# A change to a kernel

A Trainium2 kernel in raw Bass. Each change is traced through the code before it is run; then its result is given, and at the end why.

## The inputs

From the reference program:

~~~python
D_MODEL = 1024
BATCH = 1
SEQ = 1024
DEPTH = 2
DEC_BATCH = 8
DEC_SEQ = 16
PAST_LEN = 1024
CHUNK = 64
A_HEADS = 8
A_KV_HEADS = 2
A_GROUP = A_HEADS // A_KV_HEADS
HEAD_DIM = 64
A_Q = A_HEADS * HEAD_DIM
A_KV = A_KV_HEADS * HEAD_DIM
WINDOW = 128
WIN_CHUNKS = WINDOW // CHUNK
ROPE_DIM = HEAD_DIM // 4
ROPE_THETA = 500000.0
CONV_CH = D_MODEL // 2
CONV_W = 31
M_HEADS = 4
M_WIDTH = D_MODEL
M_DIM = M_WIDTH // M_HEADS
QK_CONV_W = 4
D_FF = 4 * D_MODEL
EVEN_IN = A_Q + 2 * A_KV + 2 * CONV_CH
EVEN_MIX = A_Q + CONV_CH
ODD_IN = 4 * M_WIDTH + 2 * M_HEADS
N_EVEN = (DEPTH + 1) // 2
N_ODD = DEPTH // 2
EPS = 1e-6
kernel_name = 'hybrid_streaming_swa_conformer_mlstm_step'
~~~

The reference program's inputs, by name, type and shape:

~~~text
x_prompt: float32 [1, 1024, 1024]
x_sample: float32 [8, 16, 1024]
cache_swa_k: float32 [1, 8, 128, 2, 64]
cache_swa_v: float32 [1, 8, 128, 2, 64]
state_conv: float32 [1, 8, 30, 512]
state_qk_conv: float32 [1, 8, 3, 2048]
state_mlstm_C: float32 [1, 8, 4, 256, 256]
state_mlstm_n: float32 [1, 8, 4, 256]
state_mlstm_m: float32 [1, 8, 4]
norm_mix_g: float32 [2, 1024]
norm_ffn_g: float32 [2, 1024]
norm_out_g: float32 [1024]
w_in_even: float32 [1, 1024, 1792]
attn_sink: float32 [1, 8]
conv_w: float32 [1, 31, 512]
conv_b: float32 [1, 512]
conv_ln_g: float32 [1, 512]
conv_ln_b: float32 [1, 512]
w_out_even: float32 [1, 1024, 1024]
w_in_odd: float32 [1, 1024, 4104]
qk_conv_w: float32 [1, 4, 2048]
qk_conv_b: float32 [1, 2048]
gate_b_i: float32 [1, 4]
gate_b_f: float32 [1, 4]
mlstm_norm_g: float32 [1, 1024]
w_out_odd: float32 [1, 1024, 1024]
w_ff1: float32 [2, 1024, 4096]
w_ff2: float32 [2, 4096, 1024]
~~~

## The kernel

This version passes the check below. Parts that the changes do not touch are left out, as marked.

~~~python
import concourse.bass as bass
from concourse import mybir
from contextlib import ExitStack
F32 = mybir.dt.float32
F32R = mybir.dt.float32r
ALU = mybir.AluOpType
ACT = mybir.ActivationFunctionType
AX = mybir.AxisListType.X
P = 128
D = 1024
KT = D // P
TP = 1024
NB, TB = 8, 16
T = TP + NB * TB
# ... lines 15 to 22 left out
SK = WIN + TB
# ... lines 24 to 27 left out
SLOT_IN = [2, 4, 3, 5]
# ... lines 29 to 34 left out
MD = 256
MA = MD + 1
LC = 128
NLC = TP // LC
QW = 4
QH = QW - 1
# ... lines 41 to 46 stand in the diff
U_OUT1 = U_HEAD + MH * 8
U_FF1 = U_OUT1 + 8
N_UNITS = U_FF1 + FC * 8
B_IN0, B_OUT0, B_FF0 = 0, 14, 22
B_GATE = B_FF0 + FC * 12
B_HEAD = B_GATE + 1
B_OUT1 = B_HEAD + MH * 8
B_FF1 = B_OUT1 + 8
B_END = B_FF1 + FC * 12
# ... lines 56 to 59 left out
C_LG = C_CB + CT
# ... lines 61 to 68 left out
NCOL = C_MH + MH * 16
K_ID, K_ONE, K_PERM, K_CAUS, K_BLK = range(5)
NK = 5
H_W, H_B, H_G, H_SEL = 0, 16, 20, 22
NH = H_SEL + P
NCS = 4
CS_USES = NB // NCS
SEQ = list(range(NLC - 1)) + [NLC, NLC - 1]
STREAMS = [[b] for b in range(NLC - 2)] + [[NLC - 2, NLC - 1], [], []]
# ... lines 78 to 84 stand in the diff
GATE_TO_EXP, GATE_ROWS = 20, 21
LOW = 6 * EXT + T
HIGH = (NLC + 1) * MA + 2 * QEXT + 2 * NB * P + 2 * MA + NCS * 2 * MA
def build(nc, t):
    es = ExitStack()
    with es:
        def sb(name, shape, dt=F32):
            return es.enter_context(nc.sbuf_tensor(name, shape, dt))
        def sem(name):
            return es.enter_context(nc.semaphore(name))
        cols = sb("cols", [P, NCOL])
        mats = sb("mats", [P, NK, P])
        head_par = sb("head_par", [P, NH])
        w_raw = sb("w_raw", [P, 2, D])
        w_hi = sb("w_hi", [P, 2, D], F32R)
        w_lo = sb("w_lo", [P, 2, D], F32R)
        a_hi = sb("a_hi", [P, KT, T], F32R)
        with nc.sbuf_tensor("a_lo", [P, KT, T], F32R) as a_lo:
            pass
        back = sb("back", [P, KT, T])
        low = sb("low", [P, LOW])
        rbc = sb("rbc", [P, T])
        mid = sb("mid", [P, 6784])
        with nc.sbuf_tensor("h_hi", [P, FK, T], F32R) as h_hi, nc.sbuf_tensor("h_lo", [P, FK, T], F32R) as h_lo:
            pass
        high = sb("high", [P, HIGH])
        psum = es.enter_context(nc.psum_tensor("psum", [P, 8, 512], F32))
        ident = mats[:, K_ID, :]
        ones = mats[:, K_ONE, :]
# ... lines 114 to 130 left out
        sq = take(T)
# ... lines 132 to 141 left out
        cos, sin, za, zs = take(T), take(T), take(T), take(T)
# ... lines 143 to 154 left out
        take = carve(low)
        mq, mk, mo, mv = take(2, T), take(2, T), take(2, T), take(2, T)
        ks = take(MD)
        take = carve(high)
        vaug = take(NLC + 1, MA)
        qext = take(2, QEXT)
# ... lines 161 to 167 stand in the diff
        mix = take(2, T)
        mneg = take(T)
        rows = mix[:, 0, :]
        eM = take(2, P)
        sT = take(2, P)
        tB = take(2, MA + 1)
# ... lines 174 to 180 stand in the diff
        wcb = take(MH, 16)
        wch = take(16)
        mend = take(16)
        ws8 = take(NB)
        sm = take(2, 8)
        wd = take(MH * 16)
        junk = take(MD)
        Q_INT, Q_WS, Q_G, Q_EM = range(4)
        cols_in, mats_in, cs_tab_in, cache_in, hist_in = [sem(n) for n in (
# ... lines 190 to 206 stand in the diff
                "hi", "mixed")]
        spilled, gates_act, gate_rows, g_out = sem("spilled"), sem("gates_act"), sem("gate_rows"), sem("gate_out")
        par_in, head_set, qconv, qsilu, osig, vtr, vcp = [sem("m_" + n) for n in (
            "par_in", "head_set", "conv", "silu", "ogate", "vtr", "vcopied")]
        qh_in = [sem(f"m_hist_in{i}") for i in range(4)]
        qh_out = [sem(f"m_hist_out{i}") for i in range(4)]
        es_done, e_done, st_done, intra_done, kw_done, ab_done, tb_done, num_done, c_done, cu_done, dn_done, ss_done, \
            sc_own, sc_done, hn_done, ht_done, mix_done = [sem("m_" + n) for n in (
                "scores", "decay", "gated", "intra", "kw", "numer", "inter_scaled", "num", "delta", "state", "den",
# ... lines 216 to 228 stand in the diff
        AX_R2 = AX_R1 + NT
        AX_GT = AX_R2 + NT
        AX_WC = AX_GT + 3
        AX_R3 = AX_WC + 1
        AX_R4 = AX_R3 + NT
# ... lines 234 to 265 left out
        def gain(m, k):
            return cols[:, C_G + KT * m + k:C_G + KT * m + k + 1]
# ... lines 268 to 272 left out
        def _(sp):
            def load(u, s, split):
                if split is not None:
                    sp.wait_ge(w_split, split)
                sp.dma_start(w_raw[:, s, :], t["wall"][u]).then_inc(w_in[s], 16)
# ... lines 278 to 280 left out
                for s in range(2):
                    load(2 * i + s, s, 2 * i + (s - 1))
            load(N_UNITS - 1, 0, N_UNITS - 2)
        @block.gpsimd
        def _(pool):
            def split(s, loads, units, used):
# ... lines 287 to 293 stand in the diff
                nc.gpsimd.tensor_tensor(w_lo[:, s, :], w_raw[:, s, :], w_hi[:, s, :].bitcast(F32), ALU.subtract)\
                    .then_inc(w_split, 1)
            def single(u, used):
                split(u % 2, u // 2 + 1, u + 1, used)
            def ff(u0, b0):
                before = [-1, 0] + FF_BLOCKS[:6]
                with pool.Fori(0, FC) as c:
                    for j in range(8):
                        u = u0 + j
                        split(u % 2, 4 * c + (u // 2 + 1), 8 * c + (u + 1), 12 * c + (b0 + before[j]))
            product_p = vc.rearrange("p b k -> p (b k)")
            product_s = kwm[:, 0, 0:NB * TB]
            def tap(n):
                j, r = POOL_TAPS[n]
                src, dst = ext[:, SLOT_IN[j], :], ext[:, j, :]
                sdst = sample(dst[:, TP:T], 0, TB)
                ssrc = src[:, HIST + TP:EXT].rearrange("p (b w) -> p b w", w=HIST + TB)[:, :, r:r + TB]
                w = cols[:, C_CW + CW * j + r:C_CW + CW * j + r + 1]
                if n == 0:
                    pool.wait_ge(cols_in, 16)
                    pool.wait_ge(pads, 1)
                    pool.wait_ge(hist_in, 16 * CT)
                    pool.wait_ge(ext_done, j + 1)
                    cb = cols[:, C_CB + j:C_CB + j + 1]
                    nc.gpsimd.tensor_scalar(dst[:, 0:TP], src[:, 0:TP], w, cb, ALU.mult, ALU.add)\
# ... lines 319 to 321 left out
                if n == CW:
                    pool.wait_ge(conv_done, 2 * (DVE_TAPS[3] + T3))
                m = 4 * n - 2
                parts = [(dst[:, 0:TP], src[:, r:r + TP], product_p),
# ... lines 326 to 342 left out
            pool.dma_start(vc[:, :, :], t["vcache"]).then_inc(vc_in, 16)
# ... lines 344 to 349 left out
            ff(U_FF0, B_FF0)
# ... lines 351 to 356 left out
            def head(h, last):
# ... lines 358 to 362 left out
                for p in range(NLC + 1):
                    s = p % 2
                    pool.wait_ge(ss_done, 9 * h + (p + 1))
                    nc.gpsimd.tensor_tensor(sm[:, s, 4:5], sm[:, s, 3:4], cols[:, C_POW:C_POW + 1], ALU.add)\
                        .then_inc(sc_own, 1)
                    pool.wait_ge(sc_own, 18 * h + (2 * p + 1))
                    nc.gpsimd.tensor_tensor(sm[:, s, 5:6], sm[:, s, 4:5], cols[:, C_POW + 1:C_POW + 2], ALU.pow)\
                        .then_inc(sc_own, 1)
# ... lines 371 to 376 stand in the diff
                        head_unit(p + 3)
            with pool.Fori(0, MH - 1) as h:
                head(h, False)
            head(MH - 1, True)
            with pool.Fori(0, 3) as i:
                for s in range(2):
# ... lines 383 to 388 stand in the diff
            tr = nc.tensor.transpose
            def passes(s, k, kk, b, hi, lo, first, last):
                z = 3 * (b % 2)
                n = 0
                for w, a in ((w_hi, hi), (w_hi, lo), (w_lo, hi)):
                    for i in range(NT):
                        r = mm(psum[:, z + i, 0:TN], w[:, s, k * P:(k + 1) * P], a[:, kk, tok(i)],
                               start=first and n == 0, stop=last and n == 2)
                    n += 1
                return r
            def unit(s, units, b, free, ready=None):
                pe.wait_ge(w_split, units)
                if free is not None:
                    pe.wait_ge(evicted, free)
                for k in range(KT):
                    if ready is not None:
                        ready(k)
                    r = passes(s, k, k, b, a_hi, a_lo, k == 0, k == KT - 1)
                r.then_inc(block_done, 1)
# ... lines 408 to 419 left out
            def token_sums(n, m):
                pe.wait_ge(ssq_done, KT * (m + 1))
                for i in range(NT):
                    aux(n + i, [(0, TN, (ones, ssq[:, tok(i)], True, True))])
            def split_ready(base, sums=None):
                def ready(k):
                    if sums and k == KT - 2:
                        token_sums(*sums)
                    pe.wait_ge(lo_done, base + k + 1)
                return ready
            def ff(u0, b0, base, sums):
                unit(u0 % 2, u0 + 1, b0, b0 - 1, split_ready(base, sums))
                def chunk(c):
                    for j in range(1, FK):
                        u, b = u0 + j, b0 + j
                        unit(u % 2, 8 * c + (u + 1), b, 12 * c + (b - 1))
                    for j in range(4):
                        u = u0 + FK + j
                        pe.wait_ge(w_split, 8 * c + (u + 1))
                        for o in range(2):
                            b = b0 + FK + 2 * j + o
                            pe.wait_ge(evicted, 12 * c + (b - 1))
                            for k in range(FK):
                                if j == 0 and o == 0:
                                    pe.wait_ge(h_done, FK * c + (FK * FC * (b0 > B_GATE) + k + 1 + ONE))
                                r = passes(u % 2, FK * o + k, k, b, h_hi, h_lo, k == 0, k == FK - 1)
                            r.then_inc(block_done, 1)
                with pe.Fori(0, FC - 1) as c:
                    chunk(c)
                    unit(u0 % 2, 8 * c + (u0 + 9), b0, 12 * c + (b0 + 11))
                chunk(FC - 1)
            pe.wait_ge(mats_in, 16)
            unit(0, 1, 0, None, split_ready(0))
            token_sums(AX_R0, 0)
            unit(1, 2, 1, None)
            with pe.Fori(1, 5) as i:
                for s in range(2):
                    unit(s, 2 * i + (s + 1), s, 2 * i + (s - 1))
            def rope(n, b, src):
                pe.wait_ge(evicted, b + 1)
                for i in range(NT):
                    aux(n + i, [(0, TN, (mats[:, K_PERM, :], src[:, tok(i)], True, True))])
            unit(0, 11, 10, 9)
# ... lines 463 to 469 left out
            for j in range(1, 4):
                unit((10 + j) % 2, 11 + j, 10 + j, 9 + j)
# ... lines 472 to 477 left out
            def scores(c, p):
# ... lines 479 to 481 left out
                if is_sample(c):
# ... lines 483 to 485 left out
                    pe.wait_ge(kc_done, 1)
# ... lines 487 to 496 left out
            def flip(c, p):
# ... lines 498 to 503 left out
                pe.sem_inc(pe_step, 1)
# ... lines 505 to 513 left out
            def weigh(c, p):
# ... lines 515 to 520 left out
                pe.sem_inc(pe_step, 1)
# ... lines 522 to 537 left out
            def layer_norm(n):
                if n == 2 * NCH + 1:
                    pe.wait_ge(conv_done, 2 * (DVE_TAPS[3] + T3))
                    pe.wait_ge(pool_conv, POOL_STEPS)
                    pe.wait_ge(ptb_done, 2 * NCH - 4)
                for g in {1: (0, 1), 3: (2,), 5: (3,), 6: (4,), 7: (5,)}.get(n - 2 * NCH, ()):
# ... lines 544 to 546 left out
                    if g >= NT:
                        pe.wait_ge(ln_sq, i + 1)
# ... lines 549 to 564 left out
            def normed_conv(k):
                if k == CT:
                    pe.wait_ge(ln_lo, NT)
# ... lines 568 to 582 left out
            pe.wait_ge(aux_read, AX_R3)
            def head(h, last):
# ... lines 585 to 605 left out
                def piece(m):
# ... lines 607 to 610 left out
                    if i == 0:
                        pe.wait_ge(w_split, 8 * h + (U_HEAD + j + 1))
# ... lines 613 to 616 left out
                    for k in range(KT):
                        for q, (w, a) in enumerate(((w_hi, a_hi), (w_hi, a_lo), (w_lo, a_hi))):
# ... lines 619 to 621 left out
                def scores(p):
# ... lines 623 to 627 left out
                    mm(psum[:, s, 0:P], head_par[0:MH, H_SEL:H_SEL + P], mneg[0:MH, q], start=True, stop=False)
                    mm(psum[:, s, 0:P], ident, mats[:, K_CAUS if c < NLC else K_BLK, :], start=False, stop=True)
# ... lines 630 to 643 left out
                def stream(b, c, first):
                    s = b % NCS
                    pe.wait_ge(cs_in[s], 16 * CS_USES * h + 16 * (b // NCS + 1))
                    for k in range(2):
                        r = mm(psum[:, STREAM_BANK, 0:MA], qx[:, k, b, :], csl[:, s, MA * k:MA * (k + 1)],
# ... lines 649 to 651 left out
                    pe.wait_ge(kwm_done, 8 * h + (b + 1))
                    if first:
                        pe.wait_ge(cu_done, 9 * h + (c + 2))
                    else:
                        pe.wait_ge(csu_done, 8 * h + (b + ONE))
                    for k in range(2):
                        r = mm(psum[:, 4 + k, 0:MA], kwm[:, b % 2, P * k:P * k + P], vaug[:, NLC, :],
                               start=True, stop=True)
                    r.then_inc(csc_done, 1)
# ... lines 661 to 670 left out
                pe.wait_ge(qx_done, h + 1)
                pe.wait_ge(evicted, 8 * h + (B_HEAD + 7))
                for p in range(NLC + 1):
# ... lines 674 to 679 left out
                    if c < NLC:
# ... lines 681 to 687 left out
                        if c >= 1:
                            pe.wait_ge(csu_done, 8 * h + (min(c + (c == NLC - 1), NB) + ONE))
# ... lines 690 to 699 left out
                if not last:
                    pe.wait_ge(mix_done, 9 * h + (9 + ONE))
                    pe.wait_ge(csu_done, 8 * h + (8 + ONE))
                    b = B_HEAD + 10
                    unit((U_HEAD + 2) % 2, 8 * h + (U_HEAD + 11), b, 8 * h + (b - 1))
            with pe.Fori(0, MH - 1) as h:
                head(h, False)
            head(MH - 1, True)
            pe.wait_ge(mix_done, 9 * MH + ONE)
            pe.wait_ge(csu_done, 8 * MH + ONE)
            for j in range(8):
                u, b = U_OUT1 + j, B_OUT1 + j
                unit(u % 2, u + 1, b, b - 1, split_ready(3 * KT) if j == 0 else None)
            ff(U_FF1, B_FF1, 4 * KT, (AX_R3, 3))
            token_sums(AX_R4, 4)
        @block.vector
        def _(dve):
            V = nc.vector
            for counted in [h_done, mix_done, csu_done, mix_out, cp_out] + cs_out + qh_out:
                dve.sem_inc(counted, ONE)
            def rest(m, k, n, src=None, g=None):
                dve.wait_ge(hi_done, n)
                src = x[:, k, :] if src is None else src
                V.scalar_tensor_tensor(out=a_lo[:, k, :], in0=src, scalar=1.0 if m is None else gain(m, k),
                                       in1=a_hi[:, k, :].bitcast(F32), op0=ALU.mult, op1=ALU.subtract)\
                    .then_inc(lo_done, 1)
            def add_squares(m, k):
                n = KT * m + k
                dve.wait_ge(sq_done, n + 1)
                q = (sq, hid)[k % 2]
                if k == 0:
                    V.tensor_copy(ssq[:, :], q).then_inc(ssq_done, 1)
                else:
                    dve.wait_ge(ssq_done, n)
                    V.tensor_tensor(ssq[:, :], ssq[:, :], q, ALU.add).then_inc(ssq_done, 1)
            def token_scale(n, m):
                for i in range(NT):
                    dve.wait_ge(aux_done, n + i + 1)
                    V.tensor_scalar(rbc[:, tok(i)], psum[:, 6 + (n + i) % 2, 0:TN], 1.0 / D, EPS, ALU.mult, ALU.add)\
                        .then_inc(aux_read, 1)
                dve.wait_ge(aux_read, n + NT)
                V.reciprocal(rbc[:, :], rbc[:, :]).then_inc(rsum_done, 1)
                dve.wait_ge(rbc_done, m + 1)
            def project(b, dst):
                dve.wait_ge(block_done, b + 1)
                V.tensor_tensor(by3(dst), out3(b), by3(rbc[:, :]), ALU.mult).then_inc(evicted, 1)
# ... lines 746 to 750 left out
            def ff(b0, m, last):
                hb = FK * FC * (b0 > B_GATE)
                def up(c, j):
                    dve.wait_ge(block_done, 12 * c + (b0 + j + 1))
                    dve.wait_ge(h_done, FK * c + (hb + j + ONE))
                    V.scalar_tensor_tensor(out=by3(hid), in0=out3(b0 + j), scalar=0.0, in1=by3(rbc[:, :]),
                                           op0=ALU.max, op1=ALU.mult).then_inc(evicted, 1)
                    dve.wait_ge(hsq_done, FK * c + (hb + j + 1))
                    V.tensor_tensor(h_lo[:, j, :], hid, h_hi[:, j, :].bitcast(F32), ALU.subtract).then_inc(h_done, 1)
                with dve.Fori(0, FC - 1) as c:
                    for j in range(FK):
                        up(c, j)
                    for k in range(KT):
                        residual(b0 + FK + k, 12 * c + (b0 + FK + k + 1), k)
                for j in range(FK):
                    up(FC - 1, j)
                for k in range(KT):
                    residual(b0 + FK + k, 12 * (FC - 1) + (b0 + FK + k + 1), k)
                    if not last:
                        rest(m, k, (m if m < 3 else m + 1) * KT + k + 1)
                    add_squares(m, k)
            dve.wait_ge(cols_in, 16)
            dve.wait_ge(mats_in, 16)
            for k in range(KT):
                rest(0, k, k + 1)
                add_squares(0, k)
            V.memset(ext[:, 2:CT + 2, 0:HIST], 0.0).then_inc(pads, 1)
            token_scale(AX_R0, 0)
            def glu(j):
                project(2 * j, za)
                project(2 * j + 1, zs)
                dve.wait_ge(sig_done, j + 1)
                e = ext[:, SLOT_IN[j], :]
                V.tensor_tensor(e[:, HIST:HIST + TP], za[:, 0:TP], zs[:, 0:TP], ALU.mult)
                V.tensor_tensor(sample(e[:, HIST + TP:EXT], HIST, HIST + TB), sample(za[:, TP:T], 0, TB),
                                sample(zs[:, TP:T], 0, TB), ALU.mult).then_inc(ext_done, 1)
            def conv(j, first, last):
                src, dst = ext[:, SLOT_IN[j], :], ext[:, j, :]
                sdst = sample(dst[:, TP:T], 0, TB)
                ssrc = src[:, HIST + TP:EXT].rearrange("p (b w) -> p b w", w=HIST + TB)
                n = 2 * DVE_TAPS[j]
                if first == 0:
                    w = cols[:, C_CW + CW * j:C_CW + CW * j + 1]
                    cb = cols[:, C_CB + j:C_CB + j + 1]
                    dve.wait_ge(ext_done, j + 1)
                    dve.wait_ge(pads, 1)
                    dve.wait_ge(hist_in, 16 * CT)
                    if j > 0:
                        dve.wait_ge(conv_done, n)
                        dve.wait_ge(conv_out[SLOT_IN.index(j)], 32)
                    V.tensor_scalar(dst[:, 0:TP], src[:, 0:TP], w, cb, ALU.mult, ALU.add).then_inc(conv_done, 1)
                    V.tensor_scalar(sdst, ssrc[:, :, 0:TB], w, cb, ALU.mult, ALU.add).then_inc(conv_done, 1)
                    first = 1
                with dve.Fori(first, last) as r:
                    w = cols[:, bass.ds(r + (C_CW + CW * j), 1)]
                    dve.wait_ge(conv_done, 2 * r + (n - 1))
                    V.scalar_tensor_tensor(out=dst[:, 0:TP], in0=src[:, bass.ds(r, TP)], scalar=w,
                                           in1=dst[:, 0:TP], op0=ALU.mult, op1=ALU.add).then_inc(conv_done, 1)
                    dve.wait_ge(conv_done, 2 * r + n)
                    V.scalar_tensor_tensor(out=sdst, in0=ssrc[:, :, bass.ds(r, TB)], scalar=w,
                                           in1=sdst, op0=ALU.mult, op1=ALU.add).then_inc(conv_done, 1)
            def rope(n, dst, tile):
                for i in range(NT):
# ... lines 814 to 816 left out
                    V.tensor_tensor(dst[:, tok(i)], dst[:, tok(i)], cos[:, tok(i)], ALU.mult).then_inc(rope_done, 1)
                    dve.wait_ge(aux_read, n + i + 1)
                    dve.wait_ge(rope_done, 2 * (NT * tile + i) + 1)
                    V.tensor_tensor(dst[:, tok(i)], dst[:, tok(i)], za[:, tok(i)], ALU.add).then_inc(rope_done, 1)
# ... lines 821 to 841 left out
            dve.wait_ge(rope_done, 2 * NT)
            V.tensor_copy(kc[:, :, WIN:SK], sample(kT[:, TP:T], 0, TB)).then_inc(kc_done, 1)
# ... lines 844 to 862 left out
            def variance(i):
# ... lines 864 to 868 left out
                V.reciprocal(rows_v[:, tok(i)], rows_v[:, tok(i)]).then_inc(ln_v, 1)
            def scaled(i):
                dve.wait_ge(ln_rstd, i + 1)
                V.tensor_tensor(ext[:, 0:CT, tok(i)], ext[:, 0:CT, tok(i)],
                                rows_v[:, tok(i)].unsqueeze(1).to_broadcast([P, CT, TN]), ALU.mult)\
                    .then_inc(ln_scaled, 1)
            def conv_split(i):
                dve.wait_ge(ln_y, CT * (i + 1))
                V.tensor_scalar(a_hi[:, CT:2 * CT, tok(i)], ext[:, 0:CT, tok(i)], 1.0, None, ALU.mult)\
                    .then_inc(ln_hi, 1)
                dve.wait_ge(ln_hi, i + 1)
                V.tensor_tensor(a_lo[:, CT:2 * CT, tok(i)], ext[:, 0:CT, tok(i)],
                                a_hi[:, CT:2 * CT, tok(i)].bitcast(F32), ALU.subtract).then_inc(ln_lo, 1)
# ... lines 882 to 890 left out
            def maxima(c, p):
                n = 2 * c + p
                width, col = (1, 4) if is_sample(c) else (2, 2 * p)
                if is_sample(c):
                    src = psum[:, p, 0:SK].unsqueeze(1)
                else:
                    w = CH * (c + 1) if isinstance(c, int) and c < 2 else 3 * CH
                    src = psum[:, p, 0:384].rearrange("p (v k) -> p v k", v=2)[:, :, 0:w]
# ... lines 899 to 901 left out
                V.tensor_reduce(st[:, p, 0:width], src, AX, ALU.max).then_inc(stat_done, 1)
# ... lines 903 to 956 left out
            dve.wait_ge(rope_done, 2 * NT * 5)
            V.memset(qs[:, :, :, :], 0.0).then_inc(stat_done, 1)
            V.memset(obs[:, :, :], 0.0)
            V.tensor_scalar(nsink, cols[:, C_SINK:C_SINK + 5], -1.0, None, ALU.mult).then_inc(stat_done, 1)
# ... lines 961 to 995 left out
            V.tensor_tensor(by3(gz)[0:64], gsrc[0:64], by3(rbc[:, :])[0:64], ALU.mult).then_inc(evicted, 1)
# ... lines 997 to 1049 left out
            def head(h, last):
# ... lines 1051 to 1058 left out
                dve.wait_ge(cp_out, 16 * h + ONE)
                V.memset(cst[:, :, :], 0.0).then_inc(cu_done, 1)
                def qk_ext(j):
# ... lines 1062 to 1066 left out
                    V.tensor_tensor(e[:, QH:QH + 2 * TN].rearrange("p (a b) -> p a b", a=2), z[:, 0:2, :],
                                    by3(rbc[:, :])[:, 0:2, :], ALU.mult)
                    V.tensor_tensor(e[:, QH + 2 * TN:QH + TP], z[:, 2, 0:TP - 2 * TN], rbc[:, 2 * TN:TP], ALU.mult)
                    V.tensor_tensor(sample(e[:, QH + TP:QEXT], QH, QH + TB), sample(z[:, 2, TP - 2 * TN:TN], 0, TB),
                                    sample(rbc[:, TP:T], 0, TB), ALU.mult).then_inc(evicted, 1)
# ... lines 1072 to 1076 left out
                    for r in range(QW):
                        w = head_par[:, H_W + QW * i + r:H_W + QW * i + r + 1]
                        for part, (o, a) in enumerate((
                                (dst[:, 0:TP], e[:, r:r + TP]),
                                (sample(dst[:, TP:T], 0, TB), es_[:, :, r:r + TB]))):
                            if r == 0:
                                V.tensor_scalar(o, a, w, head_par[:, H_B + i:H_B + i + 1], ALU.mult, ALU.add)\
# ... lines 1084 to 1091 left out
                for b in range(NB):
                    r = V.tensor_copy(qx[:, :, b, TB * b:TB * (b + 1)], mq[:, :, TP + TB * b:TP + TB * (b + 1)])
                r.then_inc(qx_done, 1)
                dve.wait_ge(block_done, 8 * h + (B_HEAD + 7))
                V.tensor_tensor(by3(mo[:, 0, :]), out3(B_HEAD + 6), by3(rbc[:, :]), ALU.mult).then_inc(evicted, 1)
                dve.wait_ge(mix_out, 16 * h + ONE)
                def piece(m):
                    if last and m > 2:
# ... lines 1100 to 1108 left out
                    V.tensor_tensor(dst, psum[:, PIECE_BANK, 0:TN], rbc[:, tok(i)], ALU.mult)\
                        .then_inc(piece_out if i < 2 else evicted, 1)
                def gated(p):
# ... lines 1112 to 1115 left out
                    V.scalar_tensor_tensor(out=sT[:, s, :], in0=psum[:, s, P:2 * P], scalar=MD ** -0.5,
                                           in1=eM[:, s, :], op0=ALU.mult, op1=ALU.mult).then_inc(st_done, 1)
                def numerator(p):
# ... lines 1119 to 1123 left out
                    den = num[:, s, MD:MA]
# ... lines 1125 to 1131 left out
                def normed(p):
                    s = p % 2
                    dve.wait_ge(sc_done, 9 * h + (p + 1))
                    V.tensor_scalar(hn[:, s, :], num[:, s, 0:MD], sm[:, s, 6:7], 16.0, ALU.mult, ALU.mult)\
                        .then_inc(hn_done, 1)
                def gate_out(p):
# ... lines 1138 to 1141 left out
                    for k in range(2):
                        r = V.scalar_tensor_tensor(out=mix[:, k, q], in0=psum[:, 2 + k, HT:HT + P],
                                                   scalar=head_par[:, H_G + k:H_G + k + 1], in1=mo[:, k, q],
                                                   op0=ALU.mult, op1=ALU.mult)
                    r.then_inc(mix_done, 1)
                def updated(b):
                    s = b % NCS
                    dve.wait_ge(csc_done, 8 * h + (b + 1))
                    m = csl[:, s, :].rearrange("p (k e) -> p k e", k=2)
                    V.scalar_tensor_tensor(out=m, in0=m, scalar=wch[:, 8 + b:9 + b], in1=psum[:, 4:6, 0:MA],
                                           op0=ALU.mult, op1=ALU.add).then_inc(csu_done, 1)
                gated(0)
                for p in range(NLC + 1):
                    c = SEQ[p]
                    if p < NLC:
                        gated(p + 1)
                        piece(p)
                    if c < NLC:
                        dve.wait_ge(c_done, 8 * h + (c + 1))
                        V.scalar_tensor_tensor(out=cst[:, :, :], in0=cst[:, :, :], scalar=wch[:, c:c + 1],
                                               in1=psum[:, 4:6, 0:MA], op0=ALU.mult, op1=ALU.add).then_inc(cu_done, 1)
# ... lines 1163 to 1171 stand in the diff
                piece(NLC)
                gate_out(NLC)
            with dve.Fori(0, MH - 1) as h:
                head(h, False)
            head(MH - 1, True)
            for k in range(2):
                rest(None, KT - 2 + k, 4 * KT - 1 + k, src=mix[:, k, :])
            for k in range(KT):
                residual(B_OUT1 + k, B_OUT1 + k + 1, k, 48)
                if k < KT - 1:
                    add_squares(3, k)
            for k in range(KT):
                rest(3, k, 4 * KT + k + 1)
            add_squares(3, KT - 1)
# ... lines 1186 to 1192 stand in the diff
        def _(act):
            A = nc.scalar.activation
            dma = act.dma_start
            def high_part(m, k, src=None):
                src = x[:, k, :] if src is None else src
                A(a_hi[:, k, :], src, ACT.Copy, scale=1.0 if m is None else gain(m, k)).then_inc(hi_done, 1)
            def square(m, k):
                n = KT * m + k
                if n >= 2:
                    act.wait_ge(ssq_done, n - 1)
                A((sq, hid)[k % 2], x[:, k, :], ACT.Square).then_inc(sq_done, 1)
            def root(m):
                act.wait_ge(rsum_done, m + 1)
                A(rbc[:, :], rbc[:, :], ACT.Sqrt).then_inc(rbc_done, 1)
            def ff(b0, m, last):
                hb = FK * FC * (b0 > B_GATE)
                def up(c, j):
                    act.wait_ge(evicted, 12 * c + (b0 + j + 1))
                    A(h_hi[:, j, :], hid, ACT.Square)
                    A(hid, hid, ACT.Square).then_inc(hsq_done, 1)
                with act.Fori(0, FC) as c:
                    for j in range(FK):
                        up(c, j)
                for k in range(KT):
                    act.wait_ge(evicted, 12 * (FC - 1) + (b0 + FK + k + 1))
                    if not last:
                        high_part(m, k)
                    square(m, k)
                    if not last:
                        dma(t["x_spill"][k], x[:, k, :]).then_inc(spilled, 16)
            dma(cols[:, :], t["cols"]).then_inc(cols_in, 16)
            dma(mats[:, :, :], t["mats"]).then_inc(mats_in, 16)
            for k in range(KT):
                dma(x[:, k, :], t["x"][k]).then_inc(x_in[k], 16)
            dma(kc[:, :, 0:WIN], t["kcache"]).then_inc(cache_in, 16)
            act.wait_ge(cols_in, 16)
            for k in range(KT):
                act.wait_ge(x_in[k], 16)
                high_part(0, k)
                square(0, k)
            act.wait_ge(lo_done, KT)
            act.wait_ge(sq_done, KT)
            for j in range(CT):
                dma(ext[:, SLOT_IN[j], HIST + TP:EXT].rearrange("p (b w) -> p b w", w=HIST + TB)[:, :, 0:HIST],
                    t["conv_hist"][j]).then_inc(hist_in, 16)
            root(0)
            act.wait_ge(rbc_done, 1)
            dma(cos, t["cos"]).then_inc(cs_tab_in, 16)
            dma(sin, t["sin"]).then_inc(cs_tab_in, 16)
            for j in range(CT):
                act.wait_ge(evicted, 2 * j + 2)
                A(zs, zs, ACT.Sigmoid).then_inc(sig_done, 1)
                act.wait_ge(ext_done, j + 1)
                e = ext[:, SLOT_IN[j], :]
                dma(t["conv_p"][j], e[:, TP:TP + HIST]).then_inc(conv_out[j], 16)
                act.wait_ge(hist_in, 16 * CT)
                dma(t["conv_s"][j], e[:, HIST + TP:EXT].rearrange("p (b w) -> p b w", w=HIST + TB)[:, :, TB:])\
                    .then_inc(conv_out[j], 16)
            act.wait_ge(evicted, 10)
            dma(t["v_p"], vT[:, TP - WIN:TP]).then_inc(kv_out, 16)
            dma(t["v_s"], vT[:, TP:T]).then_inc(kv_out, 16)
            act.wait_ge(kc_done, 1)
            dma(t["k_p"], kT[:, TP - WIN:TP]).then_inc(kv_out, 16)
            dma(t["k_s"], kc[:, :, TB:SK]).then_inc(kv_out, 16)
            def probs(c, p):
# ... lines 1258 to 1267 left out
                for v, a, w in cells:
                    A(pr[:, p, a:a + w], psum[:, p, a:a + w], ACT.Exp, bias=st[:, p, 2 + v:3 + v], scale=ATT_SCALE,
                      accum_out=st[:, p, 6 + v:7 + v])
                col = C_SINK + (4 if is_sample(c) else 2 * p)
                for v, _, _ in cells:
                    r = A(st[:, p, 10 + v:11 + v], cols[:, col + v:col + v + 1], ACT.Exp, bias=st[:, p, 2 + v:3 + v])
                r.then_inc(p_done, 1)
            def copy_first(c, p):
# ... lines 1276 to 1279 left out
                if is_sample(c):
                    A(pT[:, p, 0, :], psum[:, 2 + 2 * p, 0:P], ACT.Copy)
                    r = A(pT[0:TB, p, 1, :], psum[0:TB, 2 + 2 * p, P:2 * P], ACT.Copy)
                else:
                    w = CH if isinstance(c, int) and c == 0 else P
                    r = A(pT[0:w, p, 0:2, :], psum[0:w, 2 + 2 * p, 0:2 * P].rearrange("p (v q) -> p v q", v=2), ACT.Copy)
                r.then_inc(pt_done, 1)
            def result_high(c, p):
                n = 2 * c + p
                act.wait_ge(ot_done, n + 1)
                act.sem_inc(act_step, 1)
# ... lines 1291 to 1293 left out
            def step(c, p):
# ... lines 1295 to 1299 left out
                if 0 <= i < NT:
# ... lines 1301 to 1306 left out
                    A(lnsq[:, :, :], ext[:, 0:CT, tok(i)], ACT.Square).then_inc(ln_sq, 1)
            attention_steps(act, step)
            for i in range(NT):
                act.wait_ge(ln_v, i + 1)
                A(zs[:, tok(i)], zs[:, tok(i)], ACT.Sqrt).then_inc(ln_rstd, 1)
            for i in range(NT):
                act.wait_ge(ln_scaled, i + 1)
                for j in range(CT):
                    A(ext[:, j, tok(i)], ext[:, j, tok(i)], ACT.Silu, bias=cols[:, C_LB + j:C_LB + j + 1],
                      scale=cols[:, C_LG + j:C_LG + j + 1]).then_inc(ln_y, 1)
            act.wait_ge(ln_lo, NT)
            act.wait_ge(kv_out, 16 * 4)
            for j in range(CT):
                act.wait_ge(conv_out[j], 32)
            for k in range(KT):
                dma(x[:, k, :], t["x"][k]).then_inc(x_in[k], 16)
# ... lines 1323 to 1335 left out
            A(gz[32:36, :], gt[32:36, :], ACT.Abs).then_inc(gact_own, 1)
            act.wait_ge(gact_own, 1)
            A(gz[32:36, :], gz[32:36, :], ACT.Exp, scale=-1.0).then_inc(gact_own, 1)
            act.wait_ge(gact_own, 2)
            A(gz[32:36, :], gz[32:36, :], ACT.Ln, bias=1.0).then_inc(gates_act, 1)
# ... lines 1341 to 1345 left out
            A(wc16[0:MH, :], wc16[0:MH, :], ACT.Exp).then_inc(gates_act, 1)
            dma(t["m_out"], mend[0:MH, :]).then_inc(g_out, 16)
            act.wait_ge(gate_rows, GATE_ROWS + 2)
            def head(h, last):
                act.wait_ge(mix_done, 9 * h + ONE)
                dma(head_par[:, :], t["head_par"][h]).then_inc(par_in, 16)
                def history(i):
                    e = qext[:, i % 2, QH + TP:QEXT].rearrange("p (b w) -> p b w", w=QH + TB)
                    dma(e[:, :, 0:QH], t["qk_hist"][h, i]).then_inc(qh_in[i], 16)
                def sample_in(b):
                    s = b % NCS
                    act.wait_ge(cs_out[s], 16 * CS_USES * h + (16 * (b // NCS) + ONE))
                    dma(csl[:, s, :], t["mem_in"][h, b]).then_inc(cs_in[s], 16)
# ... lines 1359 to 1364 left out
                def turned(n, dst):
                    act.wait_ge(vtr, 10 * h + (n + 1))
                    A(dst, psum[:, 6 + n % 2, 0:MD], ACT.Copy).then_inc(vcp, 1)
                for i in range(4):
# ... lines 1369 to 1372 left out
                    dma(t["qk_p"][h, i], e[:, TP:TP + QH]).then_inc(qh_out[i], 16)
                    dma(t["qk_s"][h, i], e[:, QH + TP:QEXT].rearrange("p (b w) -> p b w", w=QH + TB)[:, :, TB:])\
                        .then_inc(qh_out[i], 16)
                    for n in range(2 * i, 2 * i + 2 + (i == 3)):
                        turned(n, vaug[:, n, 0:MD])
# ... lines 1378 to 1381 left out
                    A(dst, dst, ACT.Silu).then_inc(qsilu, 1)
# ... lines 1383 to 1386 left out
                A(mo[:, 0, :], mo[:, 0, :], ACT.Sigmoid).then_inc(osig, 1)
                act.wait_ge(head_set, 2 * h + 2)
                def decay(p):
                    s = p % 2
                    act.wait_ge(es_done, 9 * h + (p + 1))
                    A(eM[:, s, :], psum[:, s, 0:P], ACT.Exp, bias=rth[:, SEQ[p], Q_G:Q_G + 1]).then_inc(e_done, 1)
                def keys(c):
# ... lines 1394 to 1397 left out
                    A(kw[:, s, :], psum[:, z, 2 * P:2 * P + MD], ACT.Copy, scale=rth[:, c, Q_WS:Q_WS + 1])\
                        .then_inc(kw_done, 1)
                def inter(p):
                    s, z = p % 2, 3 if SEQ[p] < NLC else STREAM_BANK
                    act.wait_ge(ab_done, 9 * h + (p + 1))
                    A(tB[:, s, 0:MA], psum[:, z, 0:MA], ACT.Copy, scale=rth[:, SEQ[p], Q_INT:Q_INT + 1])\
                        .then_inc(tb_done, 1)
                def sumsq(p):
                    s = p % 2
                    act.wait_ge(dn_done, 27 * h + (3 * p + 3))
                    A(junk, num[:, s, 0:MD], ACT.Square, scale=sm[:, s, 2:3], accum_out=sm[:, s, 3:4])\
                        .then_inc(ss_done, 1)
                def masked_keys(b):
                    if b >= 2:
                        act.wait_ge(csc_done, 8 * h + (b - 1))
                    A(kwm[:, b % 2, :], ks, ACT.Copy, scale=ws8[:, b:b + 1]).then_inc(kwm_done, 1)
                def sample_out(b):
                    s = b % NCS
                    act.wait_ge(csu_done, 8 * h + (b + 1 + ONE))
                    dma(t["mem_s"][h, b], csl[:, s, :]).then_inc(cs_out[s], 16)
                def ogate(m):
# ... lines 1419 to 1422 left out
                    A(mo[:, 1, tok(m)], mo[:, 1, tok(m)], ACT.Sigmoid).then_inc(osig, 1)
# ... lines 1424 to 1426 left out
                for p in range(NLC + 1):
# ... lines 1428 to 1440 left out
                    if p >= 2:
                        for b in STREAMS[p - 2]:
                            if b + NCS < NB:
                                sample_in(b + NCS)
                    if last and LAST_O <= p < LAST_O + MH - 1:
                        act.wait_ge(block_done, B_OUT1)
# ... lines 1447 to 1456 stand in the diff
                if not last:
                    dma(t["mix_spill"][h], mix[:, :, :]).then_inc(mix_out, 16)
            with act.Fori(0, MH - 1) as h:
                head(h, False)
            head(MH - 1, True)
            for k in range(2):
                high_part(None, KT - 2 + k, mix[:, k, :])
            for i in range(4):
                act.wait_ge(qh_out[i], 32 * MH + ONE)
            for k in range(KT):
                dma(x[:, k, :], t["x_spill"][k]).then_inc(x_in[k], 16)
            for s in range(NCS):
                act.wait_ge(cs_out[s], 16 * CS_USES * MH + ONE)
            act.wait_ge(cp_out, 16 * MH + ONE)
# ... lines 1471 to 1474 left out
            for k in range(KT):
                if k == KT - 1:
                    act.wait_ge(evicted, B_OUT1 + KT)
                high_part(3, k)
            square(3, KT - 1)
# ... lines 1480 to 1493 stand in the diff
    "qk_s": (MH, 4, P, NB, QH), "mem_p": (MH, P, 2, MA), "mem_s": (MH, NB, P, 2 * MA), "m_out": (MH, 16),
    "x_spill": (KT, P, T), "mix_spill": (MH, P, 2, T),
}
def _lay_out(i):
    import numpy as np
    def by_k(w):
# ... lines 1500 to 1522 left out
    heads = w[:, :4 * D].reshape(D, 4, MH, MD)[:, [2, 1, 0, 3]].transpose(0, 2, 1, 3).reshape(D, 4 * D)
    units += [by_k(gates), by_k(heads), by_k(i["w_out_odd"][0]), ffn(1)]
    a["wall"] = np.concatenate(units)
# ... lines 1526 to 1542 left out
    c[:, C_POW] = MD * EPS
    c[:, C_POW + 1] = -0.5
    c[0:MH, C_MH:C_MH + MH * 16] = np.repeat(np.eye(MH, dtype=np.float32), 16, axis=1)
    a["cols"] = c
# ... lines 1547 to 1557 left out
    a["mats"] = m
# ... lines 1559 to 1561 left out
    cos, sin = np.ones((P, T), np.float32), np.zeros((P, T), np.float32)
    for base in (0, 8, HD, HD + 8):
        cos[base:base + 8] = np.cos(ang)
        sin[base:base + 8] = np.sin(ang)
    a["cos"], a["sin"] = cos, sin
    a["kcache"] = i["cache_swa_k"][0].transpose(2, 3, 0, 1).reshape(P, NB, WIN)
    a["vcache"] = i["cache_swa_v"][0].transpose(1, 0, 2, 3).reshape(WIN, NB, P)
    a["conv_hist"] = i["state_conv"][0].reshape(NB, HIST, CT, P).transpose(2, 3, 0, 1)
# ... lines 1570 to 1575 left out
    a["qk_hist"] = by_head(i["state_qk_conv"][0])
# ... lines 1577 to 1582 left out
    a["head_par"] = hp
    mem = np.concatenate([i["state_mlstm_C"][0].transpose(0, 1, 3, 2), i["state_mlstm_n"][0][..., None]], axis=-1)
    a["mem_in"] = mem.reshape(NB, MH, 2, P, MA).transpose(1, 0, 3, 2, 4).reshape(MH, NB, P, 2 * MA)
# ... lines 1586 to 1626 left out
~~~

## The check

Each version is built for the chip and then run in the instruction-level simulator with its race detector on. The run must end, and the outputs must be finite and agree with the reference within bounds. A version can fail by a data race, a semaphore race, a deadlock, NaN or inf, wrong values, a read of memory that it has not written, or a refusal by the build. The simulator fills memory that was never written with NaN and refuses most reads of bytes that still belong to an earlier tile.

## Change 1, to the kernel above

~~~diff
--- before.py
+++ after.py
@@ -41,6 +41,7 @@
 QEXT = QH + TP + NB * (QH + TB)
 FC = 8
 FK = 4
+POOL_Y = 2
 U_IN0, U_OUT0, U_FF0 = 0, 14, 22
 U_GATE = U_FF0 + FC * 8
 U_HEAD = U_GATE + 1
@@ -78,7 +79,6 @@
 PIECE_BANK, STREAM_BANK = 6, 7
 PIECES = 6
 LAST_O = 2
-RELOADED = [[], [0], [1], [2], [3], [4, 5]]
 HT = 288
 ONE = 1
 NSINK = 2
@@ -161,7 +161,7 @@
         qx = take(2, NB, P)
         cst = take(2, MA)
         csl = take(NCS, 2 * MA)
-        high_end = sb("kwm", [P, 2, MD])
+        kwm = sb("kwm", [P, 2, MD])
         take = carve(high)
         gz, gt, glf, gb, gg, gd, gm, gp = [take(T) for _ in range(8)]
         take = carve(mid)
@@ -174,7 +174,6 @@
         num = take(2, MA + 1)
         kw = take(2, MD)
         hn = take(2, MD)
-        kwm = high_end
         rtc = take(NLC + 1, 4, MH)
         rth = take(NLC + 1, 4)
         wc16 = take(16)
@@ -190,17 +189,17 @@
             "cols_in", "mats_in", "cos_sin_in", "cache_in", "hist_in")]
         x_in = [sem(f"x_in{k}") for k in range(KT)]
         w_in = [sem(f"w_in{s}") for s in range(2)]
-        w_taken, w_high, w_split = sem("w_taken"), sem("w_high"), sem("w_split")
+        split_step, w_high, w_split = sem("split_step"), sem("w_high"), sem("w_split")
         block_done, evicted = sem("block_done"), sem("evicted")
-        sq_done, ssq_copy, ssq_done = sem("sq_done"), sem("ssq_copy"), sem("ssq_done")
+        sq_done, ssq_done = sem("sq_done"), sem("ssq_done")
         aux_done, aux_read, rsum_done, rbc_done = [sem(n) for n in ("aux_done", "aux_read", "rsum_done", "rbc_done")]
         hi_done, lo_done, hsq_done, h_done = [sem(n) for n in ("hi_done", "lo_done", "hsq_done", "h_done")]
-        pads, sig_done, ext_done, conv_done, rope_done, v_in_place, kc_done, kv_out = [sem(n) for n in (
-            "pads", "sig_done", "ext_done", "conv_done", "rope_done", "v_in_place", "kc_done", "kv_out")]
+        pads, sig_done, ext_done, conv_done, rope_done, kc_done, kv_out = [sem(n) for n in (
+            "pads", "sig_done", "ext_done", "conv_done", "rope_done", "kc_done", "kv_out")]
         conv_out = [sem(f"conv_state_out{j}") for j in range(CT)]
         pool_conv, ln_sum, ln_read = sem("pool_conv"), sem("ln_sum"), sem("ln_read")
-        ln_centred, ln_sq, ln_v, ln_rstd, ln_scaled, ln_y, ln_hi, ln_lo = [sem("ln_" + n) for n in (
-            "centred", "sq", "var", "rstd", "scaled", "y", "hi", "lo")]
+        ln_sq, ln_v, ln_rstd, ln_scaled, ln_y, ln_hi, ln_lo = [sem("ln_" + n) for n in (
+            "sq", "var", "rstd", "scaled", "y", "hi", "lo")]
         q_staged, s_done, stat_done, m_done, p_done, t_done, pt_done, ptb_done, pe_step, pv_done, den_done, o_done, ot_done, \
             ahi_done, mixed = [sem("att_" + n) for n in (
                 "staged", "scores", "stat", "max", "probs", "tr", "tr_copied", "tr_last_copied", "step", "pv", "den", "out", "out_tr",
@@ -216,13 +215,13 @@
                 "ss", "pow", "scale", "hn", "hT", "mix")]
         cs_in = [sem(f"m_cs_in{s}") for s in range(NCS)]
         cs_out = [sem(f"m_cs_out{s}") for s in range(NCS)]
-        qx_done, kwm_done, csc_done, csu_done, cp_out, mix_out, mix_in = [sem("m_" + n) for n in (
-            "qx", "kwm", "sample_delta", "sample_state", "prompt_out", "mix_out", "mix_in")]
+        qx_done, kwm_done, csc_done, csu_done, cp_out, mix_out = [sem("m_" + n) for n in (
+            "qx", "kwm", "sample_delta", "sample_state", "prompt_out", "mix_out")]
         gact_own = sem("gates_act_own")
         vc_in, v_old_out, act_step = sem("cached_values_in"), sem("v_old_out"), sem("act_step")
         piece_done, piece_out = sem("piece_done"), sem("piece_out")
         mix_back = [sem(f"mix_back{h}") for h in range(MH)]
-        y_done, y_out = sem("y_done"), sem("y_out")
+        y_done, y_pool, y_scaled, y_out = sem("y_done"), sem("y_pool"), sem("y_scaled"), sem("y_out")
         block = es.enter_context(nc.Block())
         AX_R0, AX_KROPE, AX_V, AX_QROPE = 0, 3, 6, 12
         AX_R1 = AX_QROPE + 4 * NT
@@ -287,7 +286,7 @@
                 pool.wait_ge(w_in[s], loads * 16)
                 if used is not None:
                     pool.wait_ge(block_done, used)
-                pool.sem_inc(w_taken, 1)
+                pool.sem_inc(split_step, 1)
                 nc.gpsimd.tensor_scalar(w_hi[:, s, :], w_raw[:, s, :], 1.0, 1.0, ALU.mult, ALU.mult)\
                     .then_inc(w_high, 1)
                 pool.wait_ge(w_high, units)
@@ -371,6 +370,14 @@
                     pool.wait_ge(sc_own, 18 * h + (2 * p + 2))
                     nc.gpsimd.tensor_tensor(sm[:, s, 6:7], sm[:, s, 5:6], sm[:, s, 2:3], ALU.mult)\
                         .then_inc(sc_done, 1)
+                    if last and p > LAST_O:
+                        k = p - LAST_O - 1
+                        pool.wait_ge(mix_back[k // 2], 16)
+                        nc.gpsimd.tensor_scalar(a_hi[:, k, :], back[:, k, :], 1.0, 1.0, ALU.mult, ALU.mult)\
+                            .then_inc(hi_done, 1)
+                        pool.wait_ge(hi_done, 3 * KT + k + 1)
+                        nc.gpsimd.tensor_tensor(a_lo[:, k, :], back[:, k, :], a_hi[:, k, :].bitcast(F32),
+                                                ALU.subtract).then_inc(lo_done, 1)
                     if p in (1, 2):
                         head_unit(p + 7)
                     if p in (7, 8) and not last:
@@ -383,6 +390,9 @@
                     u = U_OUT1 + 2 + s
                     split(u % 2, i + (u // 2 + 1), 2 * i + (u + 1), 2 * i + (B_OUT1 + s + 1))
             ff(U_FF1, B_FF1)
+            pool.wait_ge(rbc_done, 5)
+            for k in range(KT - POOL_Y, KT):
+                nc.gpsimd.tensor_tensor(x[:, k, :], x[:, k, :], rbc[:, :], ALU.mult).then_inc(y_pool, 1)
         @block.tensor
         def _(pe):
             mm = nc.tensor.matmul
@@ -1163,9 +1173,6 @@
                     numerator(p)
                     for b in STREAMS[p]:
                         updated(b)
-                    if last and p > LAST_O:
-                        for k in RELOADED[p - LAST_O - 1]:
-                            rest(None, k, 3 * KT + k + 1, src=back[:, k, :])
                     if p >= 1:
                         gate_out(p - 1)
                     normed(p)
@@ -1186,7 +1193,7 @@
             token_scale(AX_R3, 3)
             ff(B_FF1, 4, True)
             token_scale(AX_R4, 4)
-            for k in range(KT):
+            for k in range(KT - POOL_Y):
                 V.scalar_tensor_tensor(out=x[:, k, :], in0=x[:, k, :], scalar=gain(4, k), in1=rbc[:, :],
                                        op0=ALU.mult, op1=ALU.mult).then_inc(y_done, 1)
         @block.scalar
@@ -1447,10 +1454,6 @@
                         act.wait_ge(mix_out, 16 * (MH - 1) + ONE)
                         g = p - LAST_O
                         dma(back[:, 2 * g:2 * g + 2, :], t["mix_spill"][g]).then_inc(mix_back[g], 16)
-                    if last and p > LAST_O:
-                        for k in RELOADED[p - LAST_O - 1]:
-                            act.wait_ge(mix_back[k // 2], 16)
-                            high_part(None, k, back[:, k, :])
                 act.wait_ge(cu_done, 9 * h + 9)
                 dma(t["mem_p"][h], cst[:, :, :]).then_inc(cp_out, 16)
                 act.wait_ge(mix_done, 9 * h + (9 + ONE))
@@ -1480,14 +1483,18 @@
             root(3)
             ff(B_FF1, 4, True)
             root(4)
-            for k in range(KT):
+            for k in range(KT - POOL_Y):
                 act.wait_ge(y_done, k + 1)
+                dma(t["y"][k], x[:, k, :]).then_inc(y_out, 16)
+            for i in range(POOL_Y):
+                k = KT - POOL_Y + i
+                act.wait_ge(y_pool, i + 1)
+                A(x[:, k, :], x[:, k, :], ACT.Copy, scale=gain(4, k)).then_inc(y_scaled, 1)
+                act.wait_ge(y_scaled, i + 1)
                 dma(t["y"][k], x[:, k, :]).then_inc(y_out, 16)
             act.wait_ge(y_out, 16 * KT)
             act.wait_ge(g_out, 16)
 F = "float32"
-_SHAPES_IN = ["x", "wall", "cols", "mats", "cos", "sin", "kcache", "vcache", "conv_hist", "head_par", "qk_hist",
-              "mem_in"]
 _OUTS = {
     "y": (KT, P, T), "conv_p": (CT, P, HIST), "conv_s": (CT, P, NB, HIST), "v_p": (P, WIN), "v_s": (P, NB * TB),
     "v_old": (WIN - TB, NB, P), "k_p": (P, WIN), "k_s": (P, NB, WIN), "qk_p": (MH, 4, P, QH),
~~~

### Trace

1. The hunks, in order.
- `POOL_Y = 2` is added and `RELOADED` removed.
- `high_end` is renamed `kwm` and the alias is dropped; same shape.
- Semaphores: `w_taken` becomes `split_step`; `ssq_copy`, `v_in_place`, `ln_centred`, `mix_in` go; `y_pool`, `y_scaled` are new.
- Pool `split` increments `split_step` instead of `w_taken`.
- Pool `head`, last head, p > 2: waits `mix_back[k // 2]`, writes `a_hi[:, k, :]` (inc `hi_done`), waits `hi_done`, writes `a_lo[:, k, :]` (inc `lo_done`).
- Pool end: waits `rbc_done` 5, multiplies `x[:, 6:8]` by `rbc`, inc `y_pool`.
- DVE: the `rest` calls on `back` go; the final scaling covers k = 0..5.
- ACT: the `mix_back` waits and `high_part` on `back` go; k = 6, 7 get a gain Copy, `y_scaled`, then the store.
- `_SHAPES_IN` is removed.

2. Renames and removed names. `kwm` is the same allocation under the same tensor name "kwm". No printed line uses the four removed semaphores, `_SHAPES_IN`, or a wait on `w_taken`. A use in the omitted lines cannot be checked.

3. The new Pool split, run by hand. KT = 8, NLC = 8, p runs 0..8, LAST_O = 2, so k = p − 3.
- p = 3: k = 0, `mix_back[0]` ≥ 16, `hi_done` wait 25.
- p = 6: k = 3, `mix_back[1]`, wait 28.
- p = 8: k = 5, `mix_back[2]`, wait 30.
All six blocks are covered, as in the old list. ACT loads `back[:, 2g:2g+2, :]` at p = 2, 3, 4 for g = 0, 1, 2. Each load follows `act.wait_ge(block_done, B_OUT1)`, so TensorE's head blocks have finished with `a_hi`/`a_lo` before `mix_back` fires. Each `mix_back[g]` has one DMA, and the wait is for the full 16. The read of `back` and the overwrite of the operands are closed by that wait.

4. Operands. An F32R output from `nc.gpsimd.tensor_scalar(..., 1.0, 1.0, mult, mult)`, then a subtract of the `.bitcast(F32)` view, uses SBUF only, the memory GpSimd can reach. The value is `back − hi`, equal to the old `rest(None, ...)` with scalar 1.0. The Pool-to-Pool read of `a_hi` sits behind `pool.wait_ge(hi_done, 3 * KT + k + 1)`, provided that count names Pool's own increment.

5. Who increments `hi_done` from 24 to 32? Before the change every increment came from ACT's `high_part`: k = 0..5 inside the head (25..30), then `high_part(None, KT - 2 + k, mix[:, k, :])` for 31 and 32. One engine, one order. Now 25..30 come from Pool and 31, 32 from ACT. DVE's `rest(None, KT - 2 + k, 4 * KT - 1 + k, ...)` waits 31 and 32, consistent with base 24. The question: is ACT's first increment ordered after Pool's last one (k = 5 at p = 8)?

6. ACT's waits before that increment: `act.wait_ge(cu_done, 9 * h + 9)` and `act.wait_ge(mix_done, 9 * h + (9 + ONE))`, which is 37 for h = 3. `mix_done` reaches 37 at DVE's `gate_out(NLC)`. That follows `normed(8)`, which waits `sc_done` ≥ 27 + 9 = 36. Pool raises `sc_done` to 36 with the `sm[:, s, 6:7]` multiply at p = 8. The new block for k = 5 stands after that instruction in Pool's program. So the chain `sc_done` 36 → `hn_done` → transpose → `mix_done` 37 → ACT `high_part` carries knowledge of Pool only up to the `sc_done` instruction. That covers k = 0..4 (`hi_done` 29, `lo_done` 29), and not k = 5.

7. Consequence for `hi_done`. From 29, two increments are unordered: Pool's for `a_hi[:, 5, :]` and ACT's for `a_hi[:, 6, :]`. `pool.wait_ge(hi_done, 30)` can be met by ACT's increment while Pool's own write is in flight, and the subtract then reads `a_hi[:, 5, :]` unfinished. DVE's wait for 31 can be met by ACT's k = 6 and k = 7 increments with Pool's still outstanding; that case is harmless for DVE's data, though the count is again ambiguous. In time Pool's `tensor_scalar` over 1152 elements probably lands before the DVE, PE, DVE, ACT chain ends, but no line orders it. The wait for 30 can be met by either of two increments.

8. The same question for `lo_done`. Before, DVE made all of 25..32. Now Pool makes 25..30 and DVE 31, 32. DVE's `rest` for k = 6 waits only `hi_done` ≥ 31. That includes at best Pool's high half of k = 5, never its subtract. TensorE's `split_ready(3 * KT)` waits `lo_done` ≥ 24 + k + 1, so 30 for k = 5. DVE's increment for `a_lo[:, 6, :]` can supply the 30th count while Pool still writes `a_lo[:, 5, :]`, and the passes for k = 5 would read it early. This is a second ambiguous wait, with a data race behind it. It comes after the `hi_done` one in the chain.

9. Could the new Pool waits deadlock? At p = 3 Pool waits `mix_back[0]`, issued at ACT's p = 2 after `block_done` ≥ B_OUT1 and `mix_out`. The old ACT code blocked on the same `block_done` at p = 2 and on `mix_back` at p = 3. ACT's `sumsq(3)` gates Pool's p = 3. The load stands in ACT's p = 2 trip, and Pool's `sc_done` for p = 3 is already raised before it waits. `head_unit(p + 7)` at p = 1, 2 precedes the new block. The order of ACT's inner lines 1428 to 1440 is left out; the printed lines form no cycle.

10. The final scaling. `rbc_done` counts roots 0..4, so 5 is `root(4)`. That follows `rsum_done` 5, the token sums and `ssq_done` 40, hence every `square(4, k)` read and residual write of `x`. Pool's read of `rbc` and write of `x[:, 6:8]` are closed by `pool.wait_ge(rbc_done, 5)`. `y_pool` has one producer, on separate slices; ACT waits i + 1, scales by `gain(4, k)`, waits `y_scaled` and stores. The product x·rbc·gain is the old one reordered. DVE gives `y_done` 1..6 and ACT waits 1..6. Eight stores give `y_out` 128 = 16·KT. The Trainium skill, "SBUF — State Buffer", describes the DVE and GpSimd shared port as an exclusive lock, which delays one of the two and corrupts nothing.

11. Weighing. The renames and the output stage close on printed lines. The split moved to Pool leaves `hi_done` and `lo_done` each with two producers and no order at the value 30. The missing order is in the program on every schedule. The first place met is `pool.wait_ge(hi_done, 3 * KT + k + 1)` at k = 5 against ACT's increment for `mix[:, 0, :]`, then TensorE's `lo_done` wait for 30. The data races on `a_hi[:, 5, :]` and `a_lo[:, 5, :]` follow only from those waits and rank below them. The forecast is a semaphore race near the end of the last head.

Verdict before the run: it fails with a semaphore race (chance of passing: 10 in 100).

### Result

The version failed with a semaphore race.

~~~text
SemaphoreRace: Activation (I-11300) increments semaphore 126:hi_done from 30 to 31 and is not ordered after Pool (I-1012)'s wait for it >= 30, which can be met by Pool (I-1010) (incremented it to 30) and also by this update: on hardware the wait may pass after either.
~~~

## Trying a fix

Step 7 found this: Pool's I-1010 raises 126:hi_done to 30, I-1012's wait reads it, and ACT's I-11300 (30 to 31, `mix[:, 0, :]`) is ordered after neither. Step 8 adds the `lo_done` twin. ACT must first wait for Pool's sixth `lo_done` increment, 30.

~~~diff
--- before.py
+++ after.py
@@ -1463,4 +1463,5 @@
                 head(h, False)
             head(MH - 1, True)
+            act.wait_ge(lo_done, 4 * KT - 2)
             for k in range(2):
                 high_part(None, KT - 2 + k, mix[:, k, :])
~~~

Pool's 30th `lo_done` increment follows its `hi_done` wait, so ACT's increments come later. DVE adds to `lo_done` only after `hi_done` 31, so neither ACT's nor TensorE's wait for 30 is ambiguous. Pool's last block needs only ACT's earlier loads and `sumsq`, so no cycle appears. A fault hidden in the later output stage is the remaining risk. Chance of passing: 88 in 100.

The patched version passed the check.

The run confirms that ACT's wait for `lo_done` 30 closes the reported race and shows no deadlock; the version was not run on a chip. It cures the fault and keeps the Pool split, giving up overlap of ACT's `mix` high parts with Pool's last block. The forecast's "needs only ACT's earlier loads and `sumsq`" is false: the block also waits for Pool's own `hi_done`. "Likely the same memory" guesses at left-out lines, and wrongly: `x` lies in `low`, an allocation apart from `back`.

## Why change 1 failed

Where every increment adds 1 and the wait is a `>=`, an increment that the wait did not count must be ordered after that wait, or after the increments counted. This rule is settled from the tools' source. In the printed lines, ACT alone raised `hi_done` before, and DVE alone `lo_done`.

On a chip, says the message, the wait may pass after either. A stale Pool reread of `a_hi[:, 5, :]` is not established; TensorE's early read of `a_lo[:, 5, :]` could do harm, depending on timing (not run).

The trace in hindsight. Steps 6 and 7 decided it. Step 9 is false in "on `mix_back` at p = 3": `RELOADED[0]` is empty, so the old ACT code first waited at p = 4. Step 6's links through `hn_done` and the transpose, step 5's single producer, and steps 2 and 9 rested partly on left-out lines. The message confirms step 5's count of 30 and step 7's guess that Pool lands first, in this run. Step 8's `lo_done` fault was never reported; the patched version closes it too, and no run tested it separately.

To carry over. When work that increments a counting semaphore moves to another engine while the old engine still increments it, check at the handover value that the old engine's next increment is ordered after the new engine's last increment or after the wait for it. An order through a signal raised earlier in the new engine's program does not cover instructions placed after it.
